# One hybrid layer: attention, state-space scan, memory attention, gating and FFN

A Trainium2 kernel in raw Bass, and a series of changes to it. Each change is traced through the code, then its result is given.

The kernel streams weight blocks through three slots: the sync engine loads `w_raw`, ACT makes `w_hi`, DVE makes `w_lo`, and PE multiplies in three products per tile into PSUM banks. Per-slot semaphores `loaded`, `hi_ready`, `lo_ready`, `gemm_done` and `bank_free` count rounds, so that each stage knows which round it may touch. Around this pipeline run four state-space groups, four attention steps of two heads each, four memory-attention heads, gating and a feed-forward part, with Pool computing decay exponents, squares and inverse roots. SBUF buffers are placed by hand at fixed kilobyte offsets, and many share bytes with buffers of other phases. Between engines, and between dependent instructions of ACT, DVE or Pool, order comes from explicit semaphore waits.

## The inputs

The reference program's inputs, by name, type and shape:

~~~text
x: float32 [1, 256, 1024]
mem: float32 [1, 256, 1024]
rel_bias: float32 [32, 8]
mix_norm_g: float32 [1, 1024]
w_in: float32 [1, 1024, 12320]
b_gate: float32 [1, 3072]
ssm_conv_w: float32 [1, 4, 3072]
ssm_conv_b: float32 [1, 3072]
ssm_dt_bias: float32 [1, 32]
ssm_A_log: float32 [1, 32]
ssm_D: float32 [1, 32]
ssm_norm_g: float32 [1, 2048]
mem_norm_g: float32 [1, 1024]
w_mem_kv: float32 [1, 1024, 2048]
w_br_attn: float32 [1, 1024, 1024]
w_br_ssm: float32 [1, 2048, 1024]
w_br_mem: float32 [1, 1024, 1024]
w_out: float32 [1, 1024, 1024]
ffn_norm_g: float32 [1, 1024]
w_ffn_up: float32 [1, 1024, 5632]
ffn_conv_w: float32 [1, 3, 5632]
ffn_conv_b: float32 [1, 5632]
w_ffn_down: float32 [1, 2816, 1024]
final_norm_g: float32 [1024]
~~~

## The kernel

This version passes the check below. Parts that the changes do not touch are left out, as marked.

~~~python
import numpy as np
import concourse.bass as bass
from concourse import mybir
F32 = mybir.dt.float32
F32R = mybir.dt.float32r
ALU = mybir.AluOpType
ACT = mybir.ActivationFunctionType
AX = mybir.AxisListType.X
P = 128
KB = 1024
EPS = 1e-6
MASKED = -1e30
D = 1024
T = 256
NT = T // P
KT = D // P
HEADS, DH = 8, 128
BUCKETS, MAX_DIST = 32, 1024
SSM = 2 * D
SHD = 64
SHEADS = SSM // SHD
GROUPS, STATE = 4, 128
HPG = SHEADS // GROUPS
GC = SSM // GROUPS
GT = GC // P
TAPS = 4
CONV_T = (SSM + 2 * GROUPS * STATE) // P
MHEADS, MDH = 4, 256
FFN = 2816
FTAPS = 3
FT = FFN // P
F_STEPS = FFN // 256
QC, KC, VC = 0, D, 2 * D
ZC = 3 * D
XC = ZC + SSM
BC = XC + SSM
CC = BC + GROUPS * STATE
DTC = CC + GROUPS * STATE
QMC = DTC + SHEADS
GATEC = QMC + D
SLOTS = 3
CW = 256
CHUNK = KT * CW
LAG = 2 * P - 1
BIAS_W = 3 * P
RA, RB, RC, RD, RE, RF, RG = 0, 8, 12, 16, 20, 24, 26
# ... lines 47 to 62 left out
def build(nc, x, mem, rel_bias, mix_norm_g, w_in, b_gate, ssm_conv_w, ssm_conv_b, ssm_dt_bias, ssm_A_log, ssm_D,
# ... lines 64 to 66 left out
    def place(name, at, shape, dtype=F32):
        return nc.alloc_sbuf_tensor_at(name, [P, *shape], dtype, offset=base + int(at * KB))
# ... lines 69 to 96 left out
    R = 100
# ... lines 98 to 130 left out
    conv_o = place("conv_o", R + 87, [6, T])
    x_dt = place("x_dt", R + 93, [NT, GC])
    z_act = place("z_act", R + 97, [GT, T])
    y_sum = place("y_sum", R + 101, [GT, T])
    sq_v = place("sq_v", R + 105, [GT, T])
    sq_h = place("sq_h", R + 109, [2, T])
    sq_g = place("sq_g", R + 111, [GROUPS, T])
    cb = place("cb", R + 115, [3 * P])
    bias_t = place("bias_t", R + 24, [HEADS, 3 * P])
    mem_nat = place("mem_nat", R + 36, [NT, D])
    gain_mem = place("gain_mem", R + 44, [D])
    junk_m = place("junk_m", R + 48, [NT, D])
    prob = place("prob", R + 99, [2, 3 * P])
    prob_t = place("prob_t", R + 102, [2, 3 * P])
    k_t = place("k_t", R + 116.5, [2, T])
    q_t = place("q_t", R + 118.5, [2, T])
    v_t = place("v_t", R + 120.5, [NT, 2 * DH])
    qm_t = place("qm_t", R + 88, [2, T])
    km_t = place("km_t", R + 90, [2, T])
    vm_t = place("vm_t", R + 92, [NT, MDH])
    mprob = place("mprob", R + 94, [NT, T])
    mprob_t = place("mprob_t", R + 96, [NT, T])
    rstd_g = place("rstd_g", R + 98, [GROUPS, T])
    o_tmp = place("o_tmp", R + 116.5, [GT, T])
    tanh_d = place("tanh_d", R + 88, [2, T])
    e_attn = place("e_attn", R + 90, [2, T])
# ... lines 157 to 173 left out
    ps = nc.alloc_psum_tensor("ps", [P, 8, 512], F32)
    acs_d = nc.dram_tensor("acs_d", (SHEADS, T), F32, kind="Internal").ap()
    bias_d = nc.dram_tensor("bias_d", (HEADS, P, BIAS_W), F32, kind="Internal").ap()
    sem = nc.alloc_semaphore
    loaded, hi_ready, lo_ready, gemm_done, bank_free = (
        [sem(f"{n}{s}") for s in range(SLOTS)] for n in ("loaded", "hi_ready", "lo_ready", "gemm_done", "bank_free"))
# ... lines 180 to 186 left out
    wdt_hi_s, wdt_lo_s, dt_mm, dt_copied, dt_turned, dt_exp, dt_step, a_exp = map(
        sem, ("wdt_hi_s", "wdt_lo_s", "dt_mm", "dt_copied", "dt_turned", "dt_exp", "dt_step", "a_exp"))
    acs_mm, acs_ready, acs_out, acs_in = map(sem, ("acs_mm", "acs_ready", "acs_out", "acs_in"))
    bias_mm, bias_copied, bias_out, bias_in = map(sem, ("bias_mm", "bias_copied", "bias_out", "bias_in"))
    conv_step, conv_tanh, conv_done, seg_ready, seg_clamped, decay_ready, decay_cb = map(
        sem, ("conv_step", "conv_tanh", "conv_done", "seg_ready", "seg_clamped", "decay_ready", "decay_cb"))
    xg_turned, cb_mm, cb_masked, xdt_ready, y_mm, z_tanh, z_ready = map(
        sem, ("xg_turned", "cb_mm", "cb_masked", "xdt_ready", "y_mm", "z_tanh", "z_ready"))
    y_step, v_ready, sq_step, g1_ready = map(sem, ("y_step", "v_ready", "sq_step", "g1_ready"))
    group_mm, group_var, group_pow, group_spread, rstd_g_ready = map(
        sem, ("group_mm", "group_var", "group_pow", "group_spread", "rstd_g_ready"))
    s_mm, s_biased, s_max, s_neg, p_exp, p_rec, p_norm, p_turned, pt_ready, o_mm, oa_hi_s, oa_lo_s = map(
        sem, ("s_mm", "s_biased", "s_max", "s_neg", "p_exp", "p_rec", "p_norm", "p_turned", "pt_ready", "o_mm",
              "oa_hi_s", "oa_lo_s"))
    norm_step, os_hi_s, os_lo_s = map(sem, ("norm_step", "os_hi_s", "os_lo_s"))
    m_in, m_gain_in, m_sumsq, m_var, m_rstd, m_scaled, m_turned, m_hi, m_lo = map(
        sem, ("m_in", "m_gain_in", "m_sumsq", "m_var", "m_rstd", "m_scaled", "m_turned", "m_hi", "m_lo"))
    ms_mm, ms_max, ms_neg, mp_exp, mp_rec, mp_norm, mp_turned, mpt_ready, mo_mm, om_hi_s, om_lo_s = map(
        sem, ("ms_mm", "ms_max", "ms_neg", "mp_exp", "mp_rec", "mp_norm", "mp_turned", "mpt_ready", "mo_mm",
              "om_hi_s", "om_lo_s"))
    g0_ready, e_step, e_summed, mg_hi_s, mg_lo_s = map(
        sem, ("g0_ready", "e_step", "e_summed", "mg_hi_s", "mg_lo_s"))
    x_again, late_gain, h_sumsq, h_var, h_rstd, h_spread, rstd_b_ready, h_turned, h_hi, h_lo = map(
        sem, ("x_again", "late_gain", "h_sumsq", "h_var", "h_rstd", "h_spread", "rstd_b_ready", "h_turned", "h_hi",
              "h_lo"))
    pads_zero, conv_begun, f_step, g_tanh, g_silu, hid_done, hid_hi_s, hid_lo_s = map(
        sem, ("pads_zero", "conv_begun", "f_step", "g_tanh", "g_silu", "hid_done", "hid_hi_s", "hid_lo_s"))
    down_done, y_added, y_sumsq, y_var, y_rstd, y_scaled, y_out = map(
        sem, ("down_done", "y_added", "y_sumsq", "y_var", "y_rstd", "y_scaled", "y_out"))
    def load(sp, r, s, w, col):
        sp.wait_ge(lo_ready[s], r + 1)
        src = w[:, bass.ds(col, CW)].rearrange("(k p) n -> p k n", p=P)
        dst = w_raw[:, s, :].rearrange("p (k n) -> p k n", k=KT)
        for half in (slice(KT // 2, KT), slice(0, KT // 2)):
            sp.dma_start(dst[:, half, :], src[:, half, :]).then_inc(loaded[s], 16)
    def load_bc(sp, r, g):
        sp.wait_ge(lo_ready[0], r + 1)
        dst = w_raw[:, 0, :].rearrange("p (k n) -> p k n", k=KT)
        for j, col in enumerate((BC, CC)):
            src = w_in[0][:, bass.ds(col + STATE * g, STATE)].rearrange("(k p) n -> p k n", p=P)
            sp.dma_start(dst[:, :, j * P:(j + 1) * P], src).then_inc(loaded[0], 16)
    def load_down(sp, r, s, f):
        sp.wait_ge(lo_ready[s], r + 1)
        src = w_ffn_down[0][bass.ds(2 * P * f, 2 * P), :].rearrange("(k p) n -> p k n", p=P)
        dst = w_raw[:, s, :].rearrange("p (k n) -> p k n", k=2)
        for k in range(2):
            sp.dma_start(dst[:, k, :], src[:, k, :]).then_inc(loaded[s], 16)
    def split_hi(act, r, s, first=False):
        act.wait_ge(loaded[s], 32 * (r + 1))
        if not first:
            act.wait_ge(gemm_done[s], r)
        act.activation(w_hi[:, s, :], w_raw[:, s, :], ACT.Copy).then_inc(hi_ready[s], 1)
    def split_lo(dve, r, s):
        dve.wait_ge(hi_ready[s], r + 1)
        dve.tensor_tensor(w_lo[:, s, :], w_raw[:, s, :], w_hi[:, s, :].bitcast(F32),
                          ALU.subtract).then_inc(lo_ready[s], 1)
    def gemm_cols(pe, r, s, hi, lo, k0=0, banks=None, free=None, start=True, stop=True):
        pe.wait_ge(lo_ready[s], r + 2)
        for b in [s] if free is None else free:
            pe.wait_ge(bank_free[b], r + 1)
        for j in range(2):
            o = ps[:, s, j * T:(j + 1) * T] if banks is None else ps[:, banks[j], 0:T]
            mm = cols_part(pe, s, j, range(KT), o, hi, lo, k0, start, stop)
        mm.then_inc(gemm_done[s], 1)
    def cols_part(pe, s, j, ks, o, hi, lo, k0=0, start=True, stop=True):
        for k in ks:
            w = slice(k * CW + j * P, k * CW + (j + 1) * P)
            mm = three(pe, o, (w_hi[:, s, w], w_lo[:, s, w]), (hi[:, k0 + k, :], lo[:, k0 + k, :]),
                       start and k == ks[0], stop and k == ks[-1])
        return mm
    def three(pe, o, a, b, start, stop, **kw):
        pe.matmul(o, a[0], b[0], start=start, stop=False, **kw)
        pe.matmul(o, a[0], b[1], start=False, stop=False, **kw)
        return pe.matmul(o, a[1], b[0], start=False, stop=stop, **kw)
    def rows_part(pe, s, t, ks, hi, lo, start, stop, **kw):
        for k in ks:
            cut, w = slice(t * P, (t + 1) * P), slice(k * CW, (k + 1) * CW)
            mm = three(pe, ps[:, s, t * CW:(t + 1) * CW], (hi[:, k, cut], lo[:, k, cut]),
                       (w_hi[:, s, w], w_lo[:, s, w]), start and k == ks[0], stop and k == ks[-1], **kw)
        return mm
    def gemm_rows(pe, r, s, hi, lo):
        pe.wait_ge(lo_ready[s], r + 2)
        pe.wait_ge(bank_free[s], r + 1)
        for t in range(NT):
            mm = rows_part(pe, s, t, range(KT), hi, lo, True, True)
        mm.then_inc(gemm_done[s], 1)
    def down_part(pe, s, t):
        for k in range(2):
            for half in range(2):
                cut, w = slice(t * P, (t + 1) * P), slice(k * D + half * 512, k * D + half * 512 + 512)
                mm = three(pe, ps[:, 4 + 2 * t + half, :], (hid_hi[:, k, cut], hid_lo[:, k, cut]),
                           (w_hi[:, s, w], w_lo[:, s, w]), False, False, skip_group_check=True)
        return mm
    def open_bank(pe, b):
        z = zero_s[:].bitcast(mybir.dt.bfloat16)
        pe.matmul(ps[:, b, :].rearrange("p (a n) -> p a n", n=P), z, z.unsqueeze(1).to_broadcast([P, 4, P]),
                  start=True, stop=False, skip_group_check=True)
    def turn(pe, src, k, t, bank):
        o = (k % 2) * T + t * P
        return pe.transpose(ps[:, bank, o:o + P], src[:, t, k * P:(k + 1) * P], ident)
    def halves(b):
        return ps[:, b, :].rearrange("p (a n) -> p a n", a=2)
    def on_all(v, n):
        return v.rearrange("(a d) -> a d", a=1).to_broadcast([P, n])
    def rows(v):
        return v.rearrange("(c p) -> c p", p=P)
    def conv_tile(s, j, g):
        return GROUPS * GT + GROUPS * j + g if s == 0 else GT * g + 2 * (s - 1) + j
    def gate_tanh(act, dst, s, col):
        for j in range(2):
            a = act.activation(dst[:, j, :], ps[:, s, j * T:(j + 1) * T], ACT.Tanh,
                               bias=cols_gate[:, bass.ds(col + j, 1)], scale=0.5)
        a.then_inc(bank_free[s], 1)
    with nc.Block() as block:
        @block.sync
        def _(sp):
            wi = w_in[0]
            def up_rows(v):
                return v.rearrange("j (c p) -> (j c) p", p=P)
# ... lines 306 to 329 left out
            def load_acs(g):
                sp.dma_start(acs_b[:, bass.ds(HPG * g, HPG), :], acs_d[bass.ds(HPG * g, HPG), :].rearrange(
                    "(a h) t -> a h t", a=1).to_broadcast([P, HPG, T])).then_inc(acs_in, 16)
            load(sp, 1, 0, wi, ZC)
            load(sp, 1, 1, wi, ZC + CW)
            load(sp, 1, 2, wi, GATEC + D)
            sp.wait_ge(acs_ready, 2)
            sp.dma_start(acs_d, acs_row[0:SHEADS, :]).then_inc(acs_out, 16)
            load_bc(sp, 2, 1)
            sp.wait_ge(acs_out, 16)
            load_acs(0)
            load(sp, 2, 1, wi, XC + GC)
            load(sp, 2, 2, wi, XC + CW + GC)
            sp.wait_ge(acs_in, 16)
            load_acs(1)
            load(sp, 3, 0, wi, ZC + GC)
            load(sp, 3, 1, wi, ZC + CW + GC)
            load(sp, 3, 2, wi, GATEC + D + CW)
            sp.wait_ge(bias_copied, 1)
            sp.dma_start(bias_d, bias_row[0:HEADS, :].unsqueeze(1).to_broadcast([HEADS, P, BIAS_W])
                         ).then_inc(bias_out, 16)
            with sp.Fori(2, GROUPS) as g:
                r = 2 * g
                load_bc(sp, r, g)
                load(sp, r, 1, wi, XC + GC * g)
                load(sp, r, 2, wi, XC + CW + GC * g)
                sp.wait_ge(acs_in, 16 * g)
                load_acs(g)
                load(sp, r + 1, 0, wi, ZC + GC * g)
                load(sp, r + 1, 1, wi, ZC + CW + GC * g)
                load(sp, r + 1, 2, wi, GATEC + D + CW * g)
            load(sp, RB, 0, wi, KC)
            load(sp, RB, 1, wi, QC)
            sp.wait_ge(seg_ready, 6)
            sp.wait_ge(bias_out, 16)
            for c0, at, n in ((0, LAG, P), (P, LAG - P, T)):
                src = bass.AP(tensor=bias_d.tensor, offset=at, ap=[[BIAS_W - 1, P], [P * BIAS_W, HEADS], [1, n]])
                sp.dma_start(bias_t[:, :, c0:c0 + n], src).then_inc(bias_in, 16)
            sp.dma_start(mem_nat[:], mem[0].rearrange("(t p) d -> p t d", p=P)).then_inc(m_in, 16)
            sp.dma_start(gain_mem[:], on_all(mem_norm_g[0], D)).then_inc(m_gain_in, 16)
            load(sp, RB, 2, wi, VC)
            with sp.Fori(1, 4) as i:
# ... lines 372 to 378 left out
            with sp.Fori(0, 4) as i:
                load(sp, RD + i, 0, w_br_ssm[0, 0:D], CW * i)
                load(sp, RD + i, 1, w_br_ssm[0, D:2 * D], CW * i)
                load(sp, RD + i, 2, wi, GATEC + CW * i)
            sp.wait_ge(os_lo_s, GROUPS)
            sp.wait_ge(oa_lo_s, 4)
            sp.dma_start(h_nat[:], x_tiles).then_inc(x_again, 16)
# ... lines 386 to 407 left out
        def _(pe):
# ... lines 409 to 438 left out
            gemm_cols(pe, 0, 1, tok_hi, tok_lo)
            pe.wait_ge(dt_step, 19)
            pe.matmul(ps[:, 7, 0:SHEADS], tri_wide[:, 0:P], da_s[:, 0, :], start=True, stop=True)
            pe.matmul(ps[:, 7, SHEADS:2 * SHEADS], tri_wide[:, P:2 * P], da_s[:, 0, :], start=True, stop=False)
# ... lines 443 to 460 left out
            def scan(n):
                pe.wait_ge(xdt_ready, 2 * n)
                pe.wait_ge(decay_cb, n)
                for h in range(HPG):
                    half, c = SHD * (h % 2), h // 2
                    o = ps[half:half + SHD, 6 + c // 2, (c % 2) * T:(c % 2 + 1) * T]
                    pe.matmul(o, x_dt[:, 0, h * SHD:(h + 1) * SHD], decay[:, h, 0:T], start=True, stop=False)
                    mm = pe.matmul(o[:, P:T], x_dt[:, 1, h * SHD:(h + 1) * SHD], decay[:, h, T:T + P], start=False,
                                   stop=True)
                mm.then_inc(y_mm, 1)
# ... lines 471 to 477 left out
            def scores(i):
                pe.wait_ge(bank_free[0], RB + 2 + i)
                pe.wait_ge(bank_free[1], RB + 2 + i)
                for a in range(2):
                    pe.matmul(ps[:, 3 + a, 0:P], q_t[:, a, 0:P], k_t[:, a, 0:P], start=True, stop=True)
                    mm = pe.matmul(ps[:, 3 + a, P:3 * P], q_t[:, a, P:T], k_t[:, a, :], start=True, stop=True)
                mm.then_inc(s_mm, 1)
            def turn_probs(n):
                pe.wait_ge(m_lo, KT // 2)
                pe.wait_ge(p_norm, 4 * n)
                for a in range(2):
                    for b in range(3):
                        mm = pe.transpose(ps[:, 5 + a, b * P:(b + 1) * P], prob[:, a, b * P:(b + 1) * P], ident)
                    mm.then_inc(p_turned, 1)
            def attend(n):
                pe.wait_ge(bank_free[2], RB + 1 + n)
                pe.wait_ge(pt_ready, 2 * n)
                for a in range(2):
                    pe.matmul(ps[:, 7, a * T:(a + 1) * T], v_t[:, 0, a * DH:(a + 1) * DH], prob_t[:, a, 0:T],
                              start=True, stop=False)
                    mm = pe.matmul(ps[:, 7, a * T + P:(a + 1) * T], v_t[:, 1, a * DH:(a + 1) * DH],
                                   prob_t[:, a, T:T + P], start=False, stop=True)
                mm.then_inc(o_mm, 1)
# ... lines 501 to 504 left out
            scores(0)
            pe.wait_ge(m_scaled, NT)
            for j in range(KT // 2):
                if j >= 2:
                    pe.wait_ge(m_lo, j - 1)
                for k in (2 * j, 2 * j + 1):
                    for t in range(NT):
                        mm = turn(pe, mem_nat, k, t, 5 + j % 2)
                mm.then_inc(m_turned, 1)
            with pe.Fori(1, 4) as i:
                gemm_cols(pe, RB + i, 0, tok_hi, tok_lo)
# ... lines 516 to 520 left out
            def mem_scores(i):
                pe.wait_ge(bank_free[0], RC + 2 + i)
                pe.wait_ge(bank_free[1], RC + 2 + i)
                for t in range(NT):
                    for d in range(2):
                        mm = pe.matmul(ps[:, 3, t * T:(t + 1) * T], qm_t[:, d, t * P:(t + 1) * P], km_t[:, d, :],
                                       start=d == 0, stop=d == 1)
                mm.then_inc(ms_mm, 1)
            def turn_mem_probs(n):
                pe.wait_ge(mp_norm, 2 * n)
                for m in range(2):
                    for t in range(NT):
                        mm = pe.transpose(ps[:, 4, m * T + t * P:m * T + (t + 1) * P], mprob[:, t, m * P:(m + 1) * P],
                                          ident)
                mm.then_inc(mp_turned, 1)
            def mem_attend(n):
                pe.wait_ge(bank_free[2], RC + 1 + n)
                pe.wait_ge(mpt_ready, n)
                for d in range(2):
                    for m in range(2):
                        mm = pe.matmul(ps[:, 5, d * T:(d + 1) * T], vm_t[:, m, d * P:(d + 1) * P], mprob_t[:, m, :],
                                       start=m == 0, stop=m == 1)
                mm.then_inc(mo_mm, 1)
            pe.wait_ge(sq_step, 3 * GROUPS)
            pe.wait_ge(oa_lo_s, 3)
            for t in range(NT):
# ... lines 547 to 549 left out
                                   stop=True)
            mm.then_inc(group_mm, 1)
            gemm_cols(pe, RC, 0, tok_hi, tok_lo)
            turn_probs(4)
            pe.wait_ge(group_pow, 1)
            for g in range(GROUPS):
                for t in range(NT):
                    n = t * GROUPS + g
                    o = (g % 2) * T + t * P
                    mm = pe.matmul(ps[:, 3 + g // 2, o:o + P], group_rstd[:, n:n + 1].to_broadcast([P, P]), ident,
                                   start=True, stop=True)
            mm.then_inc(group_spread, 1)
            pe.wait_ge(m_lo, KT // 2)
            gemm_cols(pe, RC, 1, me_hi, me_lo)
            attend(4)
            gemm_rows(pe, RC, 2, me_hi, me_lo)
            pe.wait_ge(rstd_g_ready, 1)
            mem_scores(0)
            with pe.Fori(1, 4) as i:
                gemm_cols(pe, RC + i, 0, tok_hi, tok_lo)
                turn_mem_probs(i)
                gemm_cols(pe, RC + i, 1, me_hi, me_lo)
                mem_attend(i)
                gemm_rows(pe, RC + i, 2, me_hi, me_lo)
                mem_scores(i)
            pe.wait_ge(os_lo_s, GROUPS)
            gemm_cols(pe, RD, 0, os_hi, os_lo, 0, (0, 1), (0, 1), stop=False)
            turn_mem_probs(4)
            gemm_cols(pe, RD, 1, os_hi, os_lo, KT, (0, 1), (), start=False)
# ... lines 579 to 606 left out
            def turn_h(c):
                for k in (2 * c, 2 * c + 1):
                    for t in range(NT):
                        mm = turn(pe, h_nat, k, t, 4 + c)
                mm.then_inc(h_turned, 1)
# ... lines 612 to 628 left out
            for s in (1, 2):
                cols_part(pe, s, 0, range(6, KT), ps[:, s, 0:T], tok_hi, tok_lo, start=False)
                cols_part(pe, s, 1, range(KT), ps[:, s, T:2 * T], tok_hi, tok_lo).then_inc(gemm_done[s], 1)
                if s == 1:
                    pe.wait_ge(h_rstd, NT)
# ... lines 634 to 652 left out
        def _(act):
            for t in range(NT):
                act.wait_ge(x_in[t], 16)
                act.activation(x_sc[:, t, :], x_nat[:, t, :], ACT.Square,
                               accum_out=stat[:, t:t + 1]).then_inc(x_sumsq, 1)
            split_hi(act, 0, 0, first=True)
            for j in range(KT // 2):
# ... lines 660 to 665 left out
            act.wait_ge(dtp_in, 32)
            act.activation(a_neg[:], dt_rows[:, 1, :], ACT.Exp).then_inc(a_exp, 1)
            def group(g, first=False):
                r = 2 * g
                for s in range(SLOTS):
                    act.wait_ge(gemm_done[s], r + 1)
                    if first and s == 0:
                        act.wait_ge(params_ready, 12)
                    for j in range(2):
                        c = conv_tile(s, j, g)
                        act.activation(conv_a[:, s, j, :], ps[:, s, j * T:(j + 1) * T], ACT.Identity,
                                       bias=cols_conv[:, TAPS, bass.ds(c, 1)],
                                       scale=cols_conv[:, TAPS - 1, bass.ds(c, 1)])
                    act.activation(pad_x[:, s, :, TAPS - 1:], halves(s), ACT.Copy).then_inc(bank_free[s], 1)
                    split_hi(act, r + 1, s)
                    act.wait_ge(conv_step, 18 * g + 6 * s + 6)
                    act.activation(tanh_a[:, s], conv_a[:, s], ACT.Tanh).then_inc(conv_tanh, 1)
                    if first and s == 0:
                        act.wait_ge(dt_step, 2)
                        act.activation(dt_w[2][:], dt_w[1][:], ACT.Exp).then_inc(dt_exp, 1)
                for s in range(2):
                    act.wait_ge(gemm_done[s], r + 2)
                    act.wait_ge(conv_done, 3 * g + s + 1)
                    act.activation(tanh_a[:, s], halves(s), ACT.Tanh, scale=0.5).then_inc(z_tanh, 1)
                    split_hi(act, r + 2, s)
                act.wait_ge(gemm_done[2], r + 2)
                act.wait_ge(conv_done, 3 * g + 3)
                gate_tanh(act, tanh_a[:, 2], 2, KT + 2 * g)
                split_hi(act, r + 2, 2)
                act.wait_ge(seg_clamped, 2 * g + 2)
                act.activation(decay[:], decay[:], ACT.Exp).then_inc(decay_ready, 1)
            group(0, first=True)
            with act.Fori(1, GROUPS) as g:
                group(g)
            def heads(i, first=False):
                r = RB + i
                split_hi(act, r + 1, 0)
                if not first:
                    act.wait_ge(p_turned, 2 * i - 1)
                    act.activation(prob_t[:, 0, :], ps[:, 5, 0:3 * P], ACT.Copy).then_inc(pt_ready, 1)
                act.wait_ge(gemm_done[1], r + 1)
                act.activation(q_t[:], halves(1), ACT.Copy, scale=DH ** -0.5).then_inc(bank_free[1], 1)
                split_hi(act, r + 1, 1)
                if first:
                    act.wait_ge(m_in, 16)
                    act.wait_ge(seg_ready, 2 * GROUPS)
                    for t in range(NT):
                        act.activation(junk_m[:, t, :], mem_nat[:, t, :], ACT.Square,
                                       accum_out=stat[:, 2 + t:3 + t]).then_inc(m_sumsq, 1)
                else:
                    act.wait_ge(o_mm, i)
                    act.activation(oa_hi[:, bass.ds(2 * (i - 1), 2), :], halves(7), ACT.Copy).then_inc(oa_hi_s, 1)
                act.wait_ge(gemm_done[2], r + 1)
                act.activation(v_t[:], halves(2), ACT.Copy).then_inc(bank_free[2], 1)
                split_hi(act, r + 1, 2)
                act.wait_ge(s_neg, i + 1)
                for a in range(2):
                    for t in range(NT):
                        part = prob[:, a, 0:P] if t == 0 else prob[:, a, P:3 * P]
                        n = 2 * t + a
                        act.activation(part, part, ACT.Exp, bias=soft[:, 1, n:n + 1],
                                       accum_out=soft[:, 2, n:n + 1]).then_inc(p_exp, 1)
            heads(0, first=True)
            for j in range(KT // 2):
                act.wait_ge(m_turned, j + 1)
                act.activation(me_hi[:, 2 * j:2 * j + 2, :], halves(5 + j % 2), ACT.Copy).then_inc(m_hi, 1)
            with act.Fori(1, 4) as i:
                heads(i)
            def mem_head(i, first=False):
# ... lines 735 to 738 left out
                if first:
                    act.wait_ge(p_turned, 7)
                    act.activation(prob_t[:, 0, :], ps[:, 5, 0:3 * P], ACT.Copy).then_inc(pt_ready, 1)
                    act.wait_ge(group_spread, 1)
                    act.activation(rstd_g[:].rearrange("p a n -> p (a n)"), ps[:, 3:5, :].rearrange("p a n -> p (a n)"),
# ... lines 744 to 761 left out
                for t in range(NT):
                    act.activation(mprob[:, t, :], ps[:, 3, t * T:(t + 1) * T], ACT.Exp, bias=msoft[:, 1, t:t + 1],
                                   scale=MDH ** -0.5, accum_out=msoft[:, 2, t:t + 1]).then_inc(mp_exp, 1)
                split_hi(act, r + 1, 2)
            mem_head(0, first=True)
# ... lines 767 to 793 left out
            def h_high(c):
                act.wait_ge(h_turned, c + 1)
                for j in range(2):
                    k = 2 * c + j
                    act.activation(tok_hi[:, k, :], ps[:, 4 + c, j * T:(j + 1) * T], ACT.Copy,
                                   scale=cols_gate[:, 5 * KT + k:5 * KT + k + 1]).then_inc(h_hi, 1)
            split_hi(act, RF + 1, 0)
            split_hi(act, RF + 1, 1)
# ... lines 802 to 806 left out
            for t in range(NT):
                act.activation(h_sc[:, t, :], h_nat[:, t, :], ACT.Square,
                               accum_out=stat[:, 4 + t:5 + t]).then_inc(h_sumsq, 1)
            split_hi(act, RG, 0)
            def ffn(f, sa, ra, sb, rb, after_gate, after_up, last, first=False):
# ... lines 812 to 837 left out
            for t in range(NT):
                act.wait_ge(y_added, t + 1)
                act.activation(h_sc[:, t, :], h_nat[:, t, :], ACT.Square,
                               accum_out=stat[:, 6 + t:7 + t]).then_inc(y_sumsq, 1)
        @block.vector
        def _(dve):
            def gate(dst, src, done):
                dve.tensor_scalar(dst, src, 0.5, 0.5, ALU.mult, ALU.add).then_inc(done, 1)
# ... lines 846 to 868 left out
            def take(dst, n, scale):
                dve.tensor_scalar(dst, ps[:, 3, at[0]:at[0] + n], scale, None, ALU.mult).then_inc(params_ready, 1)
                at[0] += n
            take(cols_conv[:].rearrange("p a c -> p (a c)"), n_conv, 0.5)
# ... lines 873 to 880 left out
            def softplus():
                v, m, e, s_, q, p = dt_w
                steps = [0]
                def step(ins):
                    steps[0] += 1
                    ins.then_inc(dt_step, 1)
                    dve.wait_ge(dt_step, steps[0])
                dve.wait_ge(dt_mm, 1)
                dve.tensor_copy(dt_raw[0:SHEADS, :], ps[0:SHEADS, 4, 0:T]).then_inc(dt_copied, 1)
# ... lines 890 to 895 left out
                step(dve.scalar_tensor_tensor(m[:], v[:], -1.0, v[:], ALU.mult, ALU.min))
                dve.wait_ge(dt_exp, 1)
                step(dve.tensor_scalar(m[:], e[:], 2.0, None, ALU.add))
                step(dve.reciprocal(q[:], m[:]))
# ... lines 900 to 912 left out
            def take_decay_sums():
                dve.wait_ge(acs_mm, 1)
                dve.tensor_copy(acs_s[:].rearrange("p t h -> p (t h)"), ps[:, 7, 0:NT * SHEADS]).then_inc(acs_ready, 1)
                dve.tensor_copy(acs_row[0:SHEADS, :], ps[0:SHEADS, 7, T:2 * T]).then_inc(acs_ready, 1)
            def scan_out(n):
# ... lines 918 to 924 left out
                dve.scalar_tensor_tensor(v_ssm[:, bass.ds(GT * n - GT, GT), :], z_act[:], 0.5, y_sum[:], ALU.mult,
                                         ALU.mult).then_inc(v_ready, 1)
            def group(g, first=False):
                r = 2 * g
                def convolve(s):
                    dve.wait_ge(bank_free[s], r + 2)
                    for tap in range(TAPS - 1):
                        for j in range(2):
                            n = 18 * g + 6 * s + 2 * tap + j
                            if tap:
                                dve.wait_ge(conv_step, n - 1)
                            dve.scalar_tensor_tensor(
                                conv_a[:, s, j, :], pad_x[:, s, j, tap:tap + T],
                                cols_conv[:, tap, bass.ds(conv_tile(s, j, g), 1)], conv_a[:, s, j, :], ALU.mult,
                                ALU.add).then_inc(conv_step, 1)
                def activate(s):
                    dve.wait_ge(conv_tanh, 3 * g + s + 1)
                    dve.scalar_tensor_tensor(conv_o[:, 2 * s:2 * s + 2, :], tanh_a[:, s], 1.0, conv_a[:, s], ALU.add,
                                             ALU.mult).then_inc(conv_done, 1)
                def silu_z(s):
                    dve.wait_ge(z_tanh, 2 * g + s + 1)
                    dve.scalar_tensor_tensor(z_act[:, 2 * s:2 * s + 2, :], tanh_a[:, s], 1.0, halves(s), ALU.add,
                                             ALU.mult).then_inc(bank_free[s], 1)
                    split_lo(dve, r + 2, s)
                convolve(0)
                split_lo(dve, r + 1, 0)
                activate(0)
                if first:
                    softplus()
                convolve(1)
                split_lo(dve, r + 1, 1)
                if first:
                    take_decay_sums()
                else:
                    scan_out(g)
                activate(1)
                convolve(2)
                split_lo(dve, r + 1, 2)
                activate(2)
                silu_z(0)
                silu_z(1)
                dve.wait_ge(xg_turned, g + 1)
                for t in range(NT):
                    dve.tensor_tensor(x_dt[:, t, :].rearrange("p (h n) -> p h n", n=SHD),
                                      ps[:, 3 + t, :].rearrange("p (h n) -> p h n", n=SHD),
                                      dt_s[:, t, bass.ds(HPG * g, HPG)].unsqueeze(2).to_broadcast([P, HPG, SHD]),
                                      ALU.mult).then_inc(xdt_ready, 1)
                dve.wait_ge(cb_mm, g + 1)
                dve.tensor_tensor(cb[:], ps[:, 5, 0:3 * P], cb_mask, ALU.mult).then_inc(cb_masked, 1)
                dve.wait_ge(seg_ready, 2 * g + 2)
                for c in (slice(0, P), slice(T, T + P)):
                    dve.tensor_scalar(decay[:, :, c], decay[:, :, c], 0.0, None, ALU.min).then_inc(seg_clamped, 1)
                dve.wait_ge(bank_free[2], r + 3)
                gate(g1[:, bass.ds(2 * g, 2), :], tanh_a[:, 2], g1_ready)
                split_lo(dve, r + 2, 2)
                dve.wait_ge(cb_masked, g + 1)
                dve.wait_ge(decay_ready, g + 1)
                dve.tensor_tensor(decay[:], decay[:], cb[:].unsqueeze(1).to_broadcast([P, HPG, 3 * P]),
                                  ALU.mult).then_inc(decay_cb, 1)
# ... lines 984 to 986 left out
            def heads(i, first=False):
                r = RB + i
                dve.wait_ge(gemm_done[0], r + 1)
                dve.tensor_copy(k_t[:], halves(0)).then_inc(bank_free[0], 1)
                split_lo(dve, r + 1, 0)
                if not first:
                    dve.wait_ge(p_turned, 2 * i)
                    dve.tensor_copy(prob_t[:, 1, :], ps[:, 6, 0:3 * P]).then_inc(pt_ready, 1)
                split_lo(dve, r + 1, 1)
                if first:
                    scan_out(GROUPS)
                    dve.wait_ge(m_gain_in, 16)
                    for t in range(NT):
                        dve.wait_ge(m_rstd, t + 1)
                        dve.scalar_tensor_tensor(mem_nat[:, t, :], mem_nat[:, t, :], stat[:, 2 + t:3 + t],
                                                 gain_mem[:], ALU.mult, ALU.mult).then_inc(m_scaled, 1)
                    dve.wait_ge(bias_in, 32)
                    dve.wait_ge(v_ready, GROUPS)
                else:
                    dve.wait_ge(oa_hi_s, i)
                    last = bass.ds(2 * (i - 1), 2)
                    dve.tensor_tensor(oa_lo[:, last, :], halves(7), oa_hi[:, last, :].bitcast(F32),
                                      ALU.subtract).then_inc(oa_lo_s, 1)
                dve.wait_ge(s_mm, i + 1)
                dve.tensor_tensor(prob[:], ps[:, 3:5, 0:3 * P], bias_t[:, bass.ds(2 * i, 2), :],
                                  ALU.add).then_inc(s_biased, 1)
                dve.wait_ge(s_biased, i + 1)
                dve.tensor_reduce(soft[:, 0, 0:2], prob[:, :, 0:P], AX, ALU.max).then_inc(s_max, 1)
                dve.tensor_reduce(soft[:, 0, 2:4], prob[:, :, P:3 * P], AX, ALU.max).then_inc(s_max, 1)
                dve.wait_ge(s_max, 2 * i + 2)
                dve.tensor_scalar(soft[:, 1, :], soft[:, 0, :], -1.0, None, ALU.mult).then_inc(s_neg, 1)
                dve.wait_ge(p_exp, 4 * i + 4)
                dve.reciprocal(soft[:, 3, :], soft[:, 2, :]).then_inc(p_rec, 1)
                dve.wait_ge(p_rec, i + 1)
                for a in range(2):
                    for t in range(NT):
                        part = prob[:, a, 0:P] if t == 0 else prob[:, a, P:3 * P]
                        dve.tensor_scalar(part, part, soft[:, 3, 2 * t + a:2 * t + a + 1], None,
                                          ALU.mult).then_inc(p_norm, 1)
                split_lo(dve, r + 1, 2)
            heads(0, first=True)
            for j in range(KT // 2):
                dve.wait_ge(m_hi, j + 1)
                two = slice(2 * j, 2 * j + 2)
                dve.tensor_tensor(me_lo[:, two, :], halves(5 + j % 2), me_hi[:, two, :].bitcast(F32),
                                  ALU.subtract).then_inc(m_lo, 1)
            with dve.Fori(1, 4) as i:
                heads(i)
# ... lines 1035 to 1037 left out
            def mem_head(i, first=False):
                r = RC + i
                split_lo(dve, r + 1, 0)
                if first:
                    dve.wait_ge(p_turned, 8)
                    dve.tensor_copy(prob_t[:, 1, :], ps[:, 6, 0:3 * P]).then_inc(pt_ready, 1)
                    dve.wait_ge(rstd_g_ready, 1)
                for c in range(GT):
# ... lines 1046 to 1065 left out
                dve.wait_ge(ms_max, i + 1)
                dve.tensor_scalar(msoft[:, 1, :], msoft[:, 0, :], -(MDH ** -0.5), None, ALU.mult).then_inc(ms_neg, 1)
                dve.wait_ge(mp_exp, 2 * i + 2)
                dve.reciprocal(msoft[:, 3, :], msoft[:, 2, :]).then_inc(mp_rec, 1)
# ... lines 1070 to 1110 left out
                dve.tensor_tensor(e_mem[:], halves(2), e_gate[:], ALU.mult).then_inc(bank_free[2], 1)
                dve.wait_ge(bank_free[2], r + 2)
                dve.tensor_tensor(e_sum[:], e_attn[:], e_mem[:], ALU.add).then_inc(e_summed, 1)
                dve.wait_ge(mg_hi_s, i + 1)
                dve.tensor_tensor(mg_lo[:, two, :], e_sum[:], mg_hi[:, two, :].bitcast(F32),
                                  ALU.subtract).then_inc(mg_lo_s, 1)
                split_lo(dve, r + 1, 2)
            def add_h(r, s, c):
                dve.wait_ge(gemm_done[s], r + 1)
                part = h_nat[:, :, c * CW:(c + 1) * CW]
                dve.tensor_tensor(part, halves(s), part, ALU.add).then_inc(bank_free[s], 1)
            def h_low(c):
                dve.wait_ge(h_hi, 2 * c + 2)
                for j in range(2):
                    k = 2 * c + j
                    dve.scalar_tensor_tensor(tok_lo[:, k, :], ps[:, 4 + c, j * T:(j + 1) * T],
                                             cols_gate[:, 5 * KT + k:5 * KT + k + 1], tok_hi[:, k, :].bitcast(F32),
                                             ALU.mult, ALU.subtract).then_inc(h_lo, 1)
            dve.memset(pad_g[:, :, 0:FTAPS - 1], 0.0).then_inc(pads_zero, 1)
            dve.memset(pad_u[:, :, 0:FTAPS - 1], 0.0).then_inc(pads_zero, 1)
            dve.wait_ge(x_again, 16)
            add_h(RF, 0, 0)
            add_h(RF, 1, 1)
            split_lo(dve, RF + 1, 0)
            split_lo(dve, RF + 1, 1)
            add_h(RF, 2, 2)
            h_low(0)
            h_low(1)
# ... lines 1139 to 1192 left out
        def _(pool):
            def rstd(c, sumsq, var, done):
                for t in range(NT):
                    col = stat[:, c + t:c + t + 1]
                    pool.wait_ge(sumsq, t + 1)
                    pool.tensor_scalar(col, col, 1.0 / D, EPS, ALU.mult, ALU.add).then_inc(var, 1)
                    pool.wait_ge(var, t + 1)
                    pool.tensor_tensor(col, col, pow_c[:, 0:1], ALU.pow).then_inc(done, 1)
            def exponents(g):
                pool.wait_ge(acs_in, 16 * g + 16)
                heads = bass.ds(HPG * g, HPG)
                for t, c, first in ((0, slice(0, T), 0), (1, slice(T, T + P), P)):
                    pool.tensor_tensor(decay[:, :, c], acs_b[:, heads, first:T],
                                       acs_s[:, t, heads].unsqueeze(2).to_broadcast([P, HPG, T - first]),
                                       ALU.subtract).then_inc(seg_ready, 1)
            def squares(n):
                v = v_ssm[:, bass.ds(GT * n - GT, GT), :]
                pool.wait_ge(v_ready, n)
                pool.tensor_tensor(sq_v[:], v, v, ALU.mult).then_inc(sq_step, 1)
                pool.wait_ge(sq_step, 3 * n - 2)
                pool.tensor_tensor(sq_h[:], sq_v[:, 0:2, :], sq_v[:, 2:4, :], ALU.add).then_inc(sq_step, 1)
                pool.wait_ge(sq_step, 3 * n - 1)
                pool.tensor_tensor(sq_g[:, bass.ds(n - 1, 1), :], sq_h[:, 0:1, :], sq_h[:, 1:2, :],
                                   ALU.add).then_inc(sq_step, 1)
# ... lines 1217 to 1230 left out
_INS = ("x", "mem", "rel_bias", "mix_norm_g", "w_in", "b_gate", "ssm_conv_w", "ssm_conv_b", "ssm_dt_bias", "ssm_A_log",
        "ssm_D", "ssm_norm_g", "mem_norm_g", "w_mem_kv", "w_br_attn", "w_br_ssm", "w_br_mem", "w_out", "ffn_norm_g",
        "w_ffn_up", "ffn_conv_w", "ffn_conv_b", "w_ffn_down", "final_norm_g")
def kernel(**inputs):
# ... lines 1235 to 1239 left out
    aps = [nc.dram_tensor(n, a.shape, mybir.dt.from_np(a.dtype), kind="ExternalInput").ap() for n, a in arrays.items()]
    out = nc.dram_tensor("out", (1, T, D), F32, kind="ExternalOutput").ap()
# ... lines 1242 to 1245 left out
~~~

## The check

Each version is built for the chip and then run in the instruction-level simulator with its race detector on. The run must end, and the outputs must be finite and agree with the reference within bounds. A version can fail by a data race (a PSUM bank conflict among them), a semaphore race, a deadlock, NaN or inf, wrong values, a read of memory that it has not written, or a refusal by the build. The simulator fills memory that was never written with NaN and refuses most reads of bytes that still belong to an earlier tile.

## Change 1, to the kernel above

~~~diff
--- before.py
+++ after.py
@@ -340,7 +340,6 @@
             load_acs(0)
             load(sp, 2, 1, wi, XC + GC)
             load(sp, 2, 2, wi, XC + CW + GC)
-            sp.wait_ge(acs_in, 16)
             load_acs(1)
             load(sp, 3, 0, wi, ZC + GC)
             load(sp, 3, 1, wi, ZC + CW + GC)
~~~

The change removes the sync engine's `acs_in` wait between `load_acs(0)` and `load_acs(1)`. Two things are to be checked: whether some remaining wait on the sync engine makes `load_acs(0)` complete before `load_acs(1)` is issued, and whether each `acs_in` count awaited in `exponents` guarantees that the rows of `acs_b` it reads have landed.

After `load_acs(0)` the sync engine runs `load(sp, 2, 1, ...)` and `load(sp, 2, 2, ...)`, which wait for `lo_ready[1]` and `lo_ready[2]` at 3. Those counts come from `split_lo` of round 1, fed by the round 1 loads that were issued before `load_acs(0)`. In `group(0)` the slot 2 split also stands ahead of `dve.wait_ge(seg_ready, 2 * g + 2)`. Both waits can pass while `load_acs(0)` is still moving data, so `load_acs(1)` can be issued beside it.

`exponents(0)` on Pool waits for `acs_in` at 16 and then reads heads 0 to 7 of `acs_b`. Each transfer adds 16 to `acs_in`, one per DMA engine. The Trainium skill's page "DMA: Bandwidth & Descriptors" says that with two transfers in flight on one semaphore, the later one's early completions can fill the count.

Eight engines that have posted for both transfers give 16 while the other eight have posted nothing. Pool can then pass its wait at 16 with up to 64 partitions of heads 0 to 7 not landed. The count no longer tells which transfer met it, and a chip could compute wrong exponents.

Verdict: it fails with a semaphore race.

Result: the version failed with a semaphore race.

~~~text
SemaphoreRace: Pool (I-4714) waits for semaphore $147 acs_in >= 16, which can be met by SP (I-201) (incremented it to 16) and also by SP (I-208) (incremented it to 32): on hardware the wait may pass after either.
~~~

## Change 2, to the kernel above

~~~diff
--- before.py
+++ after.py
@@ -1120,9 +1120,9 @@
                 part = h_nat[:, :, c * CW:(c + 1) * CW]
                 dve.tensor_tensor(part, halves(s), part, ALU.add).then_inc(bank_free[s], 1)
             def h_low(c):
-                dve.wait_ge(h_hi, 2 * c + 2)
                 for j in range(2):
                     k = 2 * c + j
+                    dve.wait_ge(h_hi, k + 1)
                     dve.scalar_tensor_tensor(tok_lo[:, k, :], ps[:, 4 + c, j * T:(j + 1) * T],
                                              cols_gate[:, 5 * KT + k:5 * KT + k + 1], tok_hi[:, k, :].bitcast(F32),
                                              ALU.mult, ALU.subtract).then_inc(h_lo, 1)
~~~

The change replaces the single `h_hi` wait at the head of `h_low` with one wait of `k + 1` before each of its two instructions. Two things are to be checked: whether `h_hi` at `k + 1` guarantees that `tok_hi[:, k, :]` is written, and whether `h_high` and `h_low` are kept from accessing PSUM bank `4 + c` at the same time.

In `h_high(c)` ACT writes `tok_hi[:, k, :]` first for k = 2c and then for k = 2c + 1, and each activation raises `h_hi` by one. ACT's queue is strictly in order, and an update attached to an engine instruction fires on its completion. `h_hi` at `k + 1` therefore means that `tok_hi[:, k, :]` is written before DVE uses it, so the operand is safe.

Both activations also read PSUM bank `4 + c` on all 128 partitions: j = 0 takes columns 0 to 255 and j = 1 takes columns 256 to 511. In `h_low(0)` the first DVE instruction waits for `h_hi` at 1, which the j = 0 activation alone supplies. The wait for 2 stands only before the second DVE instruction. While ACT reads columns 256 to 511 of bank 4 for j = 1, DVE may read columns 0 to 255 of that bank.

The Trainium skill's page "PSUM — Partial Sum Buffer" states that two engines on one bank and quadrant at once collide, reads against reads and disjoint columns included. Colliding reads can return wrong data on a chip, so bank 4 is raced here.

Verdict: it fails with a data race.

Result: the version failed with a data race.

~~~text
PsumBankConflict: PSUM bank conflict (core 0): DVE READ(ps) and the earlier Activation READ(ps) both use PSUM bank 4, partitions 0-31, and nothing orders them: the earlier instruction is Activation instruction #247 and engine DVE is only synchronized with Activation instructions through #246. Two engines may not access one 2048-byte PSUM bank within the same 32-partition quadrant at the same time, reads included and whether or not their bytes overlap (here partitions 0-127 on Activation and 0-127 on DVE): the bank is one single-ported RAM per partition and the hardware does not arbitrate. On trn2 the NEFF runs to completion and NRT reports TRAINIUM_NC_ERROR_TYPE_PSUM_COLLISION (NRT_EXEC_COMPLETED_WITH_ERR, code 1004), a colliding read can return corrupted data and a colliding Activation or DVE write is mostly dropped; measured for every pairing of a PE write, an Activation read or write and a DVE read or write in one block, clean across quadrants and across banks. Order the two with a semaphore wait, or put them on different banks. (neuron-cc's scheduler fences such pairs, in a pass concourse does not run; Tile serializes the accesses to each PSUM bank.)
[cut]
~~~

## Change 3, to the kernel above

~~~diff
--- before.py
+++ after.py
@@ -353,7 +353,6 @@
                 load_bc(sp, r, g)
                 load(sp, r, 1, wi, XC + GC * g)
                 load(sp, r, 2, wi, XC + CW + GC * g)
-                sp.wait_ge(acs_in, 16 * g)
                 load_acs(g)
                 load(sp, r + 1, 0, wi, ZC + GC * g)
                 load(sp, r + 1, 1, wi, ZC + CW + GC * g)
~~~

The change removes the sync engine's wait for `acs_in` to reach `16 * g` before `load_acs(g)` in the loop over groups. Two things are to be checked: whether the `lo_ready` waits inside the preceding loads guarantee that `load_acs(g - 1)` has completed, and whether each `acs_in` count awaited in `exponents` identifies the transfer whose `acs_b` rows it reads.

At trip g, `load(sp, r, 2, ...)` waits for `lo_ready[2]` at 2g + 1. A load of round r waits for r + 1 and its products for r + 2, so this count means that `split_lo` of round 2g − 1 has run. That split needs `split_hi` of the same round, which waited for `loaded[2]` at 64g, the full counts of all 4g transfers issued on slot 2 by then.

Round 2g − 1 of slot 2 is loaded after `load_acs(g - 1)`: round 3 after `load_acs(1)`, round 5 after `load_acs(2)`. Its transfers have 128 as the slowest dimension on both sides and use all 16 DMA engines. By the Trainium skill's page "DMA: Bandwidth & Descriptors", an engine's semaphore increment lands only after every earlier write from that engine. A full count therefore implies that `load_acs(g - 1)`, ahead of them in the sync engine's queue, has landed and posted.

`load_acs(1)` still waits for `acs_in` at 16. At g = 2 and g = 3, 32 and 48 are thus reached before the next transfer is issued. `exponents(g)` waits for 16g + 16, a count that only transfers 0 to g can supply, so its `acs_b` rows are present.

Verdict: it passes the check.

Result: the version passed the check.
